# A change to a kernel

A Trainium2 kernel in raw Bass for eight cores. Each change is traced through the code before it is run; then its result is given, and at the end why.

## The inputs

From the reference program:

~~~python
D_MODEL = 1024
BATCH = 16
SEQ = 256
DEPTH = 4
DEC_BATCH = 4
DEC_SEQ = 2048
PAST_LEN = 512
GRID_W = 64
N_MIXERS = 2
N_CONV_LAYERS = (DEPTH + 1) // 2
N_NA_LAYERS = DEPTH // 2
CONV_WIDTH = D_MODEL
CONV_K = 31
N_HEADS = 16
HEAD_DIM = D_MODEL // N_HEADS
NA_WIDTH = N_HEADS * HEAD_DIM
NA_ROW_WIN = 8
NA_COL_WIN = 16
Q_BLOCK = 128
EPS = 1e-6
NEG_INF = -1e30
def setup_inputs(seed: int = 0) -> dict:
    key = jax.random.key(seed)
    ks = jax.random.split(key, 20)
    f32 = jnp.float32
    nrm = lambda k, shape, s: jax.random.normal(k, shape, f32) * s
    return {
        'x_prompt': nrm(ks[0], (BATCH, SEQ, D_MODEL), 1.0),
        'x_sample': nrm(ks[1], (DEC_BATCH, DEC_SEQ, D_MODEL), 1.0),
        'c': nrm(ks[2], (DEC_BATCH, D_MODEL), 1.0),
        'cache_k': nrm(ks[3], (DEC_BATCH, N_NA_LAYERS, PAST_LEN, N_HEADS, HEAD_DIM), 1.0),
        'cache_v': nrm(ks[4], (DEC_BATCH, N_NA_LAYERS, PAST_LEN, N_HEADS, HEAD_DIM), 1.0),
        'c_ctx': nrm(ks[5], (D_MODEL,), 1.0),
        'norm_g': 1.0 + nrm(ks[6], (DEPTH, D_MODEL), 0.02),
        'ada_w': nrm(ks[7], (DEPTH, D_MODEL, 3 * D_MODEL), 0.5 * D_MODEL ** -0.5),
        'ada_b': nrm(ks[8], (DEPTH, 3 * D_MODEL), 0.02),
        'conv_w_in': nrm(ks[9], (N_CONV_LAYERS, D_MODEL, 3 * CONV_WIDTH), D_MODEL ** -0.5),
        'conv_dw_w': nrm(ks[10], (N_CONV_LAYERS, CONV_K, CONV_WIDTH), CONV_K ** -0.5),
        'conv_dw_b': nrm(ks[11], (N_CONV_LAYERS, CONV_WIDTH), 0.02),
        'conv_ln_g': 1.0 + nrm(ks[12], (N_CONV_LAYERS, CONV_WIDTH), 0.02),
        'conv_ln_b': nrm(ks[13], (N_CONV_LAYERS, CONV_WIDTH), 0.02),
        'conv_w_out': nrm(ks[14], (N_CONV_LAYERS, CONV_WIDTH, D_MODEL), CONV_WIDTH ** -0.5),
        'na_w_in': nrm(ks[15], (N_NA_LAYERS, D_MODEL, 4 * NA_WIDTH), D_MODEL ** -0.5),
        'na_rpb': nrm(ks[16], (N_NA_LAYERS, N_HEADS, 2 * NA_ROW_WIN - 1, 2 * NA_COL_WIN - 1), 0.1),
        'na_w_out': nrm(ks[17], (N_NA_LAYERS, NA_WIDTH, D_MODEL), NA_WIDTH ** -0.5),
        'final_g': 1.0 + nrm(ks[18], (D_MODEL,), 0.02),
    }
~~~

## The kernel

This version passes the check below. Parts that the changes do not touch are left out, as marked.

~~~python
import numpy as np
from collections import defaultdict
from contextlib import ExitStack
import concourse.bass as bass
import concourse.mybir as mybir
from concourse.bass_utils import run_bass_kernel_spmd
F32 = mybir.dt.float32
BF16 = mybir.dt.bfloat16
ALU = mybir.AluOpType
AF = mybir.ActivationFunctionType
AX = mybir.AxisListType
NCORES = 8
DEPTH = 4
D = 1024
NCH = 8
GW = 64
TP = 512
SEQ = 256
CK = 31
PAST = 512
NEG = -30000.0
EPS = 1e-6
class Tally:
    def __init__(self, nc, stack, known):
        self.nc, self.stack, self.known = nc, stack, known
        self.sems, self.count, self.at = {}, defaultdict(int), {}
    def sem(self, kind):
        if kind not in self.sems:
            self.sems[kind] = self.stack.enter_context(self.nc.semaphore("s_" + kind))
        return self.sems[kind]
    def mark(self, kind, *event, by=1):
        self.count[kind] += by
        self.at[(kind, *event)] = self.count[kind]
        return self.sem(kind), by
    def need(self, kind, *event):
        return self.sem(kind), self.known[(kind, *event)]
class Once:
    def __init__(self, eng):
        self.eng, self.seen = eng, {}
    def wait_ge(self, sem, value):
        if value > self.seen.get(sem.name, 0):
            self.seen[sem.name] = value
            self.eng.wait_ge(sem, value)
SPAN = [1584, 1568, 1296, 1280, 1024]
T0 = [0, 512, 1024, 1296, 0]
TEND = [512, 1024, 1296, 1584, 512]
LAG = 5
NU4 = 5
def tiles(l):
    return [ti for ti in range(4) if T0[ti] < SPAN[l]] + [4]
def width(l, ti):
    return 512 if ti == 4 else min(TEND[ti], SPAN[l]) - T0[ti]
def units_of(l):
    out = [("p", p, qb) for p in range(2) for qb in range(SEQ // 64)]
    out += [("s", i, cb) for i in range(SPAN[l + 1] // 256) for cb in range(4)]
    if SPAN[l + 1] % 256:
        out.append(("x", SPAN[l + 1] // 256, 0))
    return out
UNITS = {l: units_of(l) for l in (1, 3)}
def local_keys(unit):
    return SEQ if unit[0] == "p" or unit[1] == 0 else 384
def v_quads(l):
    ng = SPAN[l] // 256
    out = [[(w, g) for g in range(4)] for w in (0, 3)]
    out.append([(w, g) for w in (0, 3) for g in range(4, ng)])
    if SPAN[l] % 256:
        out.append([(2, None)])
    out.append([(4, b) for b in range(4)])
    return out
def spread_norm(l, ti):
    return l in (0, DEPTH) or ti == 4
def work_order():
    order = []
    add = order.append
    ada_items = [("ada", 0, b) for b in range(8, 12)] + [("ada", l, b) for l in range(1, DEPTH) for b in range(12)]
    ada_at = {"load": 0, "use": 0}
    def ada_load():
        if ada_at["load"] < len(ada_items):
            add(("adaload",) + ada_items[ada_at["load"]][1:])
            ada_at["load"] += 1
    def ada_step(at_once=True):
        late = []
        if ada_at["use"] < len(ada_items):
            it = ada_items[ada_at["use"]]
            ada_at["use"] += 1
            add(it)
            ada_load()
            late.append(("adasum",) + it[1:])
            if it[2] == 11 and it[1] > 0:
                late.append(("amod", it[1]))
        if at_once:
            order.extend(late)
        return late
    def ada_until(l):
        while ada_at["use"] < len(ada_items) and ada_items[ada_at["use"]][1] <= l:
            ada_step()
    def mods(l, ti):
        return [("mod" if l < DEPTH else "fin", l, ti, c) for c in range(NCH)]
    def conv_a(l, before, behind):
        j = l // 2
        tl = tiles(l)
        seq = [(n, ti) for n in range(NCH) for ti in tl]
        slast = tl[-2]
        due = []
        if l > 0:
            add(("upad", l))
        add(("taps", l, 0))
        add(("taps", l, 1))
        add(("wz", l, 0))
        for k in range(len(seq) + LAG + 1):
            if k < len(seq):
                n, ti = seq[k]
                order.extend(before.get(k, []))
                add(("ab", l, n, ti))
                order.extend(behind.get(k, []))
                while due and due[0][0] <= k:
                    add(due.pop(0)[1])
                add(("uout", l, n, ti))
                if ti == 4:
                    due.append((k + 2, ("u4", l, n, 4)))
                    if n + 2 < NCH:
                        add(("cab", l, n + 2))
                else:
                    if ti > 0:
                        due.append((k + 2, ("u4", l, n, ti - 1)))
                    if ti == slast:
                        due.append((k + 2, ("u4", l, n, ti)))
            else:
                while due:
                    add(due.pop(0)[1])
            if 0 <= k - LAG - 1:
                add(("lsum", l) + seq[k - LAG - 1])
            if 0 <= k - LAG < len(seq):
                n, ti = seq[k - LAG]
                add(("conv", l, n, ti))
                if ti == 4 and n + 2 < NCH:
                    add(("taps", l, n + 2))
            if k >= 4 and k % 4 == 0:
                ada_step()
        add(("wz", l, 1))
        ada_until(l)
    def stat(l, ti, c):
        out = [("sq", l, ti, c)]
        if c >= 2:
            out.append(("sqm", l, ti, c - 2))
        if c == NCH - 1:
            out += [("sqm", l, ti, c - 1), ("sqm", l, ti, c), ("rstd", l, ti)]
        return out
    def phase_b(l):
        tl = tiles(l + 1)
        conv = l % 2 == 0
        if conv:
            for ti in tl:
                add(("lnstat", l, ti))
            add(("lnfill", l, tl[0]))
            add(("wo", l, 0))
            add(("wo", l, 1))
            add(("nwp", l + 1, 0))
        left, gates = [], []
        for i, ti in enumerate(tl + [None]):
            late = 3 if ti is not None else 0
            for s in range(NCH + late):
                if ti is not None and s < NCH:
                    add(("z", l, ti, s))
                    if conv and i == 0 and s in (0, 2):
                        add(("spread", l, tl[s // 2]))
                    if conv and i == 0 and s == 3:
                        add(("lnfill", l, tl[1]))
                    if i >= 2 and s == 0 and l + 1 == DEPTH:
                        add(("rspread", DEPTH, tl[i - 2]))
                    gates.append(("gate", l, ti, s))
                    if i == 1 and conv and s % 2 == 1:
                        ada_step()
                if len(gates) > 1 or ti is None or s >= NCH:
                    order.extend(gates[:1])
                    gates = gates[1:]
                m = s - late
                if i > 0 and m >= 0:
                    prev = tl[i - 1]
                    add(("out", l, prev, m))
                    if ti is None and m == 0 and l + 1 == DEPTH:
                        add(("rspread", DEPTH, tl[i - 2]))
                    if m >= 2:
                        order.extend(stat(l + 1, prev, m - 2))
                    if left:
                        add(left.pop(0))
                    if m == NCH - 1:
                        order.extend(stat(l + 1, prev, NCH - 2) + stat(l + 1, prev, NCH - 1))
            if conv and i + 2 < len(tl):
                add(("lnread", l, tl[i + 2]))
            if i == 1:
                ada_until(l + 1)
            if i > 0:
                left = mods(l + 1, tl[i - 1])
            if i == 1 and l == 1:
                add(("cab", l + 1, 0))
            if ti == tl[-1] and l == 1:
                add(("cab", l + 1, 1))
        if l + 1 == DEPTH:
            add(("rspread", DEPTH, tl[-1]))
        return left
    def proj(l, n):
        out = []
        for ti in tiles(l)[:-1]:
            out.append(("k", l, n, ti))
            if ti in tiles(l + 1):
                out.append(("q", l, n, ti))
        out += [("v", l, n, i) for i in range(len(v_quads(l)) - 1)]
        out.append(("vwin", l, n))
        return out, [("k", l, n, 4), ("q", l, n, 4), ("v", l, n, len(v_quads(l)) - 1)]
    def na_a(l, tail):
        nu = len(UNITS[l])
        if l == 1:
            add(("tapsin", l))
        add(("qpad", l))
        add(("nwp", l, 1))
        add(("ctx", l, 0))
        own, prompt = proj(l, 0)
        def whole(item):
            if item[0] in "qkv":
                add(("ph", l, item, 0))
                add(("ph", l, item, 1))
            add(item)
        whole(own[0])
        add(("rspread", l, 4))
        for it in own[1:3]:
            whole(it)
        order.extend(tail)
        for it in own[3:] + prompt:
            whole(it)
        every = [(n, u) for n in range(NCH) for u in range(nu)]
        last = len(every)
        def unit(what, k):
            if 0 <= k < last:
                add((what, l) + every[k])
        halves, late, late_sums = {}, [], []
        for k in range(-2, last + 6):
            n, u = every[k] if 0 <= k < last else (None, None)
            if u == 4 and n + 1 < NCH:
                own, prompt = proj(l, n + 1)
                work = own[:5] + prompt + own[5:-1]
                steps = [4, 4, 5, 5, 6, 6, 7, 7] + list(range(8, 8 + 2 * len(work)))
                halves = {}
                for x, it in enumerate(work):
                    for h in range(2):
                        halves.setdefault(steps[2 * x + h], []).append((it, h))
            if u == 5 and n + 1 < NCH:
                add(("ctx", l, n + 1))
                if n + 2 < NCH:
                    add(("nwp", l, n + 2))
            if u == 5 and n == NCH - 1:
                add(("wz", l, 0))
            if u == 12 and n == NCH - 1:
                add(("wz", l, 1))
            unit("qk", k + 2)
            unit("pt", k)
            unit("ot", k - 4)
            unit("pv", k - 2)
            unit("max", k + 1)
            unit("ptcopy", k - 1)
            unit("gout", k - 5)
            unit("onorm", k - 3)
            for it in late_sums:
                add(it)
            late_sums = []
            for it in late:
                add(it)
            late = []
            unit("exp", k + 1)
            for it, h in halves.pop(u, []):
                add(("ph", l, it, h))
                if h == 1:
                    late.append(it)
                    if it == own[-2]:
                        late.append(own[-1])
            if u in (0, 3):
                late_sums = ada_step(False)
        add(("wo", l, 0))
        add(("wo", l, 1))
        ada_until(l + 1)
    for b in range(8):
        add(("adaload", 0, b))
    add(("cab", 0, 0))
    for ti in (1, 2, 3):
        add(("xload", 0, ti))
    add(("cab", 0, 1))
    add(("xload", 0, 4))
    ada_load()
    ada_load()
    add(("upad", 0))
    tl = tiles(0)
    def stats(*which):
        return [it for ti in which for c in range(NCH) for it in stat(0, ti, c)]
    order.extend(stats(0))
    for b in range(8):
        add(("ada", 0, b))
        add(("adasum", 0, b))
    add(("amod", 0))
    before = {k: mods(0, ti) for k, ti in enumerate(tl)}
    before[0] = [("rspread", 0, 0)] + before[0]
    behind = {0: stats(1) + [("rspread", 0, 1)] + stats(2), 1: [("rspread", 0, 2)] + stats(3),
              2: [("rspread", 0, 3)] + stats(4), 3: [("rspread", 0, 4)]}
    for l in range(DEPTH):
        if l % 2 == 0:
            conv_a(l, before, behind)
        else:
            na_a(l, left)
        left = phase_b(l)
        before, behind = {2: left}, {0: [("rspread", l + 1, 4)]}
    order.extend(left)
    return order
def bank_plan(order):
    plan, freed = {}, {}
    ring = defaultdict(int)
    def take(b, *event):
        before = freed.get(b)
        freed[b] = event
        return b, before
    def turn(banks, *event):
        ring[banks] += 1
        return take(banks[ring[banks] % len(banks)], *event)
    for it in order:
        what, l = it[0], it[1]
        key = it[1:]
        if what == "ada":
            plan[it] = [take(7, "mods", *key)]
        elif what == "sqm" and it[3] == 0:
            plan[it] = [take(7, "cmp", l, it[2])]
        elif what == "sqm":
            plan[it] = [(7, None)]
        elif what == "ab":
            plan[it] = [turn((0, 1, 2, 3), "u", *key), turn((0, 1, 2, 3), "u", *key)]
        elif what == "conv":
            plan[it] = [turn((4, 5), "lsq", *key)]
        elif what == "lsum":
            plan[it] = [take(6, "ln_var", l, tiles(l + 1)[-1])] if it[2:] == (0, tiles(l)[0]) else [(6, None)]
        elif what == "z":
            plan[it] = [turn((0, 1, 2), "zgate", *key)]
        elif what == "rspread":
            plan[it] = [take(4 + tiles(0).index(it[2]) % 2 if l == 0 else 6, "scaled", *key, NCH - 1)]
        elif what == "spread":
            plan[it] = [take(b, "lnb_fill", *key) for b in ((3, 4) if it[2] == tiles(l + 1)[0] else (5, 7))]
        elif what == "out":
            plan[it] = [turn((3, 4, 5), "x", *key)]
        elif what in ("q", "k", "v"):
            event = {"q": "qt", "k": "kout" if it[3] == 4 else "kt", "v": "vout" if it[3] == len(v_quads(l)) - 1 else "v"}[what]
            event = (event,) + key
            if what == "v" and v_quads(l)[it[3]][0][0] == 2:
                event = ("vx",) + key[:2]
            plan[it] = [turn((0, 1, 2, 3, 4, 5, 7), *event) if it[2] == 0 else take(7, *event)]
        elif what == "qk":
            b = 2 * ((it[2] * len(UNITS[l]) + it[3]) % 2)
            plan[it] = [take(b, "p", *key), take(b + 1, "p", *key)]
        elif what == "pt":
            plan[it] = [take(4 + (it[2] * len(UNITS[l]) + it[3]) % 2, "ptc", *key)]
        elif what == "pv":
            plan[it] = [take(6, "onorm", *key)]
        elif what == "ot":
            b, before = take(4 + (it[2] * len(UNITS[l]) + it[3]) % 2, "attended", *key)
            plan[it] = [(b, before if before[0] == "attended" else None)]
    return plan
NT = 4
NTR = 2
def slot_plan(order):
    plan, freed, at = {}, {}, 0
    tr_plan, tr_freed, tr_at = {}, {}, 0
    zg_plan, zg_freed, zg_at = {}, {}, 0
    def take(*event):
        nonlocal at
        t, at = at % NT, at + 1
        before = freed.get(t)
        freed[t] = (event[0] + str(t),) + event[1:] if event[0].endswith("_out") else event
        return t, before
    for it in order:
        what, key = it[0], it[1:]
        if what == "mod":
            plan[it] = [take("h", *key)]
        elif what == "fin":
            plan[it] = [take("y_out", *key)]
        elif what == "ab":
            plan[it] = [take("u", *key)]
        elif what == "z" and it[1] % 2 == 0:
            plan[it] = [take("gated", *key)]
            zg_plan[it] = zg_at % 4, zg_freed.get(zg_at % 4)
            zg_freed[zg_at % 4] = ("gated",) + key
            zg_at += 1
        elif what == "z":
            plan[it] = [take("gated", *key)]
        elif what == "k" and it[3] == 4:
            plan[it] = [take("k_out", *key)]
        elif what == "v" and it[3] == len(v_quads(it[1])) - 1:
            plan[it] = [take("v_out", *key)]
        elif what == "rstd" and not spread_norm(*key):
            l, ti = key
            t, tr_at = tr_at % NTR, tr_at + 1
            tr_plan[key] = (t, tr_freed.get(t))
            tr_freed[t] = ("scaled", l, ti, NCH - 1)
    return plan, tr_plan, zg_plan
def build_program(known):
    nc = bass.Bass("TRN2", target_bir_lowering=False)
    order = work_order()
    plan = bank_plan(order)
    temps, tr_slot, zg_slot = slot_plan(order)
    def din(name, shape):
        return nc.dram_tensor(name, list(shape), F32, kind="ExternalInput").ap()
    def dout(name, shape):
        return nc.dram_tensor(name, list(shape), F32, kind="ExternalOutput").ap()
    xt_d = {ti: din("x%d" % ti, [128, NCH, width(0, ti)]) for ti in range(4)}
    xt_d[4] = din("xp", [128, NCH, TP])
    cvec_d = din("cvec", [128, NCH, 2])
    pv_d = din("pv", [128, 11, NCH])
    adab_d = din("adab", [128, 4, 24])
    taps_d = din("taps", [128, 2, NCH, 32])
    ckT_d = din("ckT", [2, D, PAST])
    cv_d = din("cv", [2, PAST, D])
    tm_d = din("tm", [2, 8, 128, 1920])
    ident_d = din("ident", [128, 128])
    half_d = din("half", [128, 32])
    ada_w_d = din("ada_w", [4, 12, 128, NCH, 256])
    cab_d = din("cab", [16, 128, NCH, 256])
    cz_d = din("cz", [2, 2, 128, NCH, 512])
    cwout_d = din("conv_w_out", [2, 2, 128, NCH, 512])
    nwp_d = din("nwp", [16, 128, NCH, 384])
    nz_d = din("nz", [2, 2, 128, NCH, 512])
    nwout_d = din("na_w_out", [2, 2, 128, NCH, 512])
    ysT_d = dout("ysT", [D, SPAN[4]])
    ypT_d = dout("ypT", [D, TP])
    nkT_d = dout("nkT", [2, D, TP])
    nv_d = dout("nv", [2, TP, D])
    us_d = nc.dram_tensor("us", [2, NCH, 128, 15 + SPAN[0]], BF16, kind="Internal").ap()
    up_d = nc.dram_tensor("up", [2, NCH, 128, 558], BF16, kind="Internal").ap()
    rs_d = nc.dram_tensor("rs", [DEPTH + 1, 5, 512], F32, kind="Internal").ap()
    ms_d = nc.dram_tensor("ms", [2, 5, 1024], F32, kind="Internal").ap()
    with ExitStack() as st:
        T = Tally(nc, st, known)
        mark, need = T.mark, T.need
        place = {"at": 16512}
        def sb(name, shape, dt, at=None):
            n = -(-int(np.prod(shape[1:])) * (4 if dt == F32 else 2) // 32) * 32
            if at is None:
                at, place["at"] = place["at"], place["at"] + n
            assert at + n <= 229368
            return nc.alloc_sbuf_tensor_at(name, list(shape), dt, offset=at)
        XT = {ti: sb("X%d" % ti, [128, NCH, TEND[ti] - T0[ti]], F32) for ti in (0, 1, 2, 4)}
        HS = sb("HS", [128, NCH, SPAN[0]], BF16)
        HP = sb("HP", [128, NCH, TP], BF16)
        g_at = place["at"]
        GT = {ti: sb("G%d" % ti, [128, NCH, min(TEND[ti], SPAN[1]) - T0[ti]], BF16) for ti in (0, 1, 2, 4)}
        IDB = sb("IDB", [128, 128], BF16)
        IDF = sb("IDF", [128, 128], F32)
        HALF = sb("HALF", [128, 32], BF16)
        ONES = sb("ONES", [128, 1], BF16)
        POWS = sb("POWS", [128, 8], F32)
        CV = sb("CV", [128, NCH, 2], F32)
        SCT = sb("SCT", [128, NCH, 2], BF16)
        PV = sb("PVEC", [128, 11, NCH], F32)
        ADAB = sb("ADAB", [128, 4, 24], F32)
        TAPS = sb("TAPS", [128, NCH, 32], F32)
        MODS = sb("MODS", [128, 4, 2, 24], F32)
        AMOD = sb("AMOD", [128, 4, 2, NCH], F32)
        TT = [sb("T%d" % k, [128, 512], F32) for k in range(NT)]
        TR = [sb("TR%d" % k, [128, 512], F32) for k in range(NTR)]
        SQ = [sb("SQ%d" % k, [128, 512], BF16) for k in range(2)]
        LSQ = [sb("LSQ%d" % k, [128, 512], BF16) for k in range(2)]
        CMP = sb("CMP", [128, 5, 4], F32)
        RST = sb("RST", [128, 4], F32)
        MST = sb("MST", [128, 5, 2, 4], F32)
        ZG = [sb("ZG%d" % k, [128, 512], BF16) for k in range(2)] + LSQ
        ADAW = [sb("ADAW%d" % k, [128, NCH, 256], BF16) for k in range(2)]
        STS = sb("ST", [128, 8, 4], F32)
        ST = [STS[:, k, :] for k in range(8)]
        e_at = place["at"]
        XT[3] = sb("X3", [128, NCH, 288], F32)
        GT[3] = sb("G3", [128, NCH, 272], BF16)
        r_at = place["at"]
        ADA0 = [sb("ADA0_%d" % k, [128, NCH, 256], BF16, (g_at + 4096 * k) if k < 7 else r_at) for k in range(8)]
        WZ = {0: [sb("WZC%d" % k, [128, NCH, 512], BF16, r_at + 8192 * k) for k in range(2)],
              1: [sb("WZN%d" % k, [128, NCH, 512], BF16, r_at + 12416 * k) for k in range(2)]}
        WO = {0: [sb("WOC%d" % k, [128, NCH, 512], BF16, r_at + 16384 + 8192 * k) for k in range(2)],
              1: [sb("WON%d" % k, [128, NCH, 512], BF16, r_at + 21632 + 8192 * k) for k in range(2)]}
        CAB = [sb("CAB%d" % k, [128, NCH, 256], BF16, r_at + 8192 + 4096 * k) for k in range(2)]
        U4 = [sb("U4_%d" % k, [128, 4, 570], BF16, r_at + (16384 + 4576 * k if k < 4 else 43008)) for k in range(NU4)]
        UP = sb("UP", [128, 558], BF16, r_at + 34688)
        US0 = sb("US0", [128, 527], BF16, r_at + 35808)
        US = [sb("US%d" % k, [128, 512], BF16, r_at + 36864 + 1024 * k) for k in range(2)]
        DG = [sb("DG%d" % k, [128, 32, 32], BF16, r_at + 38912 + 2048 * k) for k in range(2)]
        LNB = [sb("LNB%d" % k, [128, 2 * 512], F32, r_at + 32768 + 4096 * k) for k in range(2)]
        NWP = [sb("NWP%d" % k, [128, NCH, 384], BF16, r_at + (41984, 15488)[k]) for k in range(2)]
        QT, KT, VW, QX = [], [], [], []
        for k in range(2):
            at = r_at + 21632 * k
            QT.append(sb("QT%d" % k, [128, 1280], BF16, at))
            KT.append(sb("KT%d" % k, [128, 1664], BF16, at + 2560))
            VW.append(sb("VW%d" % k, [128, 25, 128], BF16, at + 5888))
            QX.append(sb("QX%d" % k, [128, 64], BF16, at + 12288))
        QP = sb("QP", [128, TP], BF16, r_at + 12416)
        KP = sb("KP", [128, TP], BF16, r_at + 12416 + 1024)
        VP = sb("VP", [128, 4, 128], BF16, r_at + 12416 + 2048)
        KC = [sb("KC%d" % k, [128, PAST], BF16, r_at + 34048 + 2048 * k) for k in range(2)]
        VC = [sb("VC%d" % k, [128, 4, 128], BF16, r_at + 34048 + 2048 * k + 1024) for k in range(2)]
        TM = [sb("TM0", [128, 1920], BF16, r_at + 38144), sb("TM1", [128, 1920], BF16, e_at)]
        PB = [sb("P%d" % k, [128, 896], BF16, e_at + 3840 + 1792 * k) for k in range(3)]
        PT = [sb("PT%d" % k, [128, 7, 128], BF16, e_at + 9216 + 1792 * k) for k in range(2)]
        OS = [sb("OS%d" % k, [128, 64], BF16, e_at + 12800 + 128 * k) for k in range(4)]
        assert 12800 + 768 <= r_at - e_at and r_at + 48128 <= 229368
        PS = [st.enter_context(nc.psum_tensor("PS%d" % k, [128, 1024], F32)) for k in range(4)]
        def bank(b, n=512):
            return PS[b // 2][:, (b % 2) * 512:(b % 2) * 512 + n]
        def pt_bank(b):
            return bank(b).bitcast(BF16)
        def hid(ti, c, nt):
            return HP[:, c, :] if ti == 4 else HS[:, c, T0[ti]:T0[ti] + nt]
        def key_tokens(l, ti):
            return {0: (0, 512, 0), 1: (512, 512, 512), 2: (1024, 256, 1024), 3: (1296, 288, 1280)}[ti]
        def by_strip(ap):
            return ap.rearrange("p (g s r c) -> p g r s c", s=8, r=4, c=8)
        def by_row(ap):
            return ap.rearrange("p (g r s c) -> p g r s c", s=8, r=4, c=8)
        def h_pieces(l, ti, c, nt, src):
            if ti == 4 or l % 2 == 0:
                return [(hid(ti, c, nt), src)]
            m = nt // 256 * 256
            out = []
            if ti < 3:
                out += [(by_strip(HS[:, c, T0[ti] + g:T0[ti] + g + 256])[:, 0], by_row(src[:, g:g + 256])[:, 0]) for g in range(0, m, 256)]
            last = HS[:, c, 1296:1552].rearrange("p (s r c) -> p s r c", r=4, c=8)
            if ti == 2 and nt > m:
                out.append((HS[:, c, 1280:1296], src[:, 256:272]))
                out.append((last[:, 0:2, 0, :], src[:, 256:272].rearrange("p (s c) -> p s c", c=8)))
            if ti == 3:
                out.append((last[:, 2:8, 0, :], src[:, 0:48].rearrange("p (s c) -> p s c", c=8)))
                out.append((HS[:, c, 1296:1552].rearrange("p (s r c) -> p r s c", r=4, c=8)[:, 1:4], src[:, 48:240].rearrange("p (r s c) -> p r s c", r=3, c=8)))
                out.append((HS[:, c, 1552:1584], src[:, 240:272]))
            return out
        def row_pieces(l, ti, nt, dst, src):
            if ti == 4 or l % 2 == 0:
                return [(dst[:, 0:nt], src[:, 0:nt])]
            m = nt // 256 * 256
            out = [(by_row(dst[:, g:g + 256])[:, 0], by_strip(src[:, g:g + 256])[:, 0]) for g in range(0, m, 256)]
            return out + ([(dst[:, m:nt], src[:, m:nt])] if nt > m else [])
        def keys_of(unit):
            kind, i, cb = unit
            v = (0, 1, 1, 2)[cb]
            strip = (0, 1, 3, 4)[cb]
            return (strip, 0, 2, 1152 + 256 * v) if i == 0 else (strip, i - 1, 3, 384 * v)
        def chunks_of(n, unit):
            kind, i, cb = unit
            if kind == "p":
                return [(VP, 2 * i + x) for x in range(2)]
            out = [(VW[n % 2], 24 if g == 6 else 6 * cb + g) for g in range(max(i - 1, 0), i + 2)]
            return out + [(VC[n % 2], x) for x in range(4)]
        def key_count(unit):
            return local_keys(unit) + (0 if unit[0] == "p" else PAST)
        def slot_of(l, n, u):
            return n * len(UNITS[l]) + u
        def unit_at(l, k):
            return divmod(k, len(UNITS[l]))
        sq_order = [it[1:] for it in order if it[0] == "sq"]
        conv_order = [it[1:] for it in order if it[0] == "conv"]
        pow_order = [("rst" if it[0] == "rstd" else "mst",) + it[1:] for it in order if it[0] in ("rstd", "lnstat")]
        stat_order = [it[1:] for it in order if it[0] == "rstd"]
        def tile_before(l, ti):
            return tiles(l)[tiles(l).index(ti) - 1]
        def us_prev(l, n, ti):
            if ti == 3:
                return n, 1
            return n - 1, (3 if ti == 1 and 3 in tiles(l) else ti)
        def last_out(l):
            return l, tiles(l + 1)[-1], NCH - 1
        def q_pieces(ti, n, nt):
            if ti == 4:
                return [(0, 512, QP[:, :])]
            if nt == 272:
                return [(0, 256, QT[n % 2][:, 1024:1280]), (256, 272, QX[n % 2][:].rearrange("p (s r c) -> p s r c", s=2, c=8)[:, :, 0, :])]
            return [(0, nt, QT[n % 2][:, T0[ti]:T0[ti] + nt])]
        def tensor_program():
            pe, w = nc.tensor, Once(nc.tensor)
            def open_bank(it, x=0):
                b, emptied = plan[it][x]
                if emptied:
                    w.wait_ge(*need(*emptied))
                return b
            def token_sums(b, at, src, nt, c):
                for j in range(4):
                    ins = pe.matmul(bank(b)[0:nt // 4, at + j:at + j + 1], lhsT=src[:, j:nt:4], rhs=ONES[:],
                                    start=(c == 0 and j == 0), stop=(c == NCH - 1 and j == 3))
                return ins
            def project(b, wt, col, ti, nt, part=range(NCH)):
                for c in part:
                    ins = pe.matmul(bank(b, nt), lhsT=wt[:, c, col:col + 128], rhs=hid(ti, c, nt), start=(c == 0), stop=(c == NCH - 1))
                return ins
            w.wait_ge(*need("consts"))
            for it in order:
# ... lines 594 to 723 left out
                elif what == "qk":
                    _, l, n, u = it
                    unit = UNITS[l][u]
                    kind, i, cb = unit
                    b, s, nk = open_bank(it, 0), n % 2, local_keys(unit)
                    open_bank(it, 1)
                    if kind == "p":
                        w.wait_ge(*need("qt", l, n, 4))
                        w.wait_ge(*need("kt", l, n, 4))
                        for lo, tp in ((0, None), (64, (64, 64))):
                            ins = pe.matmul(bank(b)[lo:lo + 64, 512 - nk:512], lhsT=QP[lo:lo + 64, i * SEQ + cb * 64:i * SEQ + cb * 64 + 64],
                                            rhs=KP[lo:lo + 64, i * SEQ:i * SEQ + SEQ], start=True, stop=True, tile_position=tp)
                    else:
# ... lines 737 to 741 left out
                        q_of = [QX[s][lo:lo + 64, :] if kind == "x" else QT[s][lo:lo + 64, 256 * i + 64 * cb:256 * i + 64 * cb + 64] for lo in (0, 64)]
                        for lo, tp in ((0, None), (64, (64, 64))):
                            pe.matmul(bank(b)[lo:lo + 64, 512 - nk:512], lhsT=IDB[lo:lo + 64, lo:lo + 64], rhs=TM[s][lo:lo + 64, at:at + nk],
                                      start=True, stop=False, tile_position=tp)
                        for h, (lo, tp) in enumerate(((0, None), (64, (64, 64)))):
                            if kind == "x":
                                for x in range(ng):
                                    pe.matmul(bank(b)[lo:lo + 64, 128 + 128 * x:256 + 128 * x], lhsT=q_of[h], rhs=KT[s][lo:lo + 64, 256 * (g0 + x):256 * (g0 + x) + 128],
                                              start=False, stop=(x == ng - 1), tile_position=tp)
                            else:
                                k_of = KT[s][lo:lo + 64, 0:1536].rearrange("p (g k) -> p g k", k=256)[:, g0:g0 + ng, 32 * strip:32 * strip + 128]
                                pe.matmul(bank(b)[lo:lo + 64, 512 - nk:512], lhsT=q_of[h], rhs=k_of, start=False, stop=True, tile_position=tp)
                        for h, (lo, tp) in enumerate(((0, None), (64, (64, 64)))):
                            ins = pe.matmul(bank(b + 1)[lo:lo + 64, :], lhsT=q_of[h], rhs=KC[s][lo:lo + 64, :], start=True, stop=True, tile_position=tp)
                    ins.then_inc(*mark("s_ps", l, n, u))
                elif what == "pt":
                    _, l, n, u = it
                    k = slot_of(l, n, u)
                    chunks = chunks_of(n, UNITS[l][u])
                    w.wait_ge(*need("p", l, n, u))
                    b = open_bank(it)
# ... lines 763 to 765 left out
                elif what == "pv":
                    _, l, n, u = it
                    unit = UNITS[l][u]
                    k = slot_of(l, n, u)
                    chunks = chunks_of(n, unit)
                    if unit[0] == "p":
                        w.wait_ge(*need("vp", l, n))
                    else:
# ... lines 774 to 777 left out
                        w.wait_ge(*need("vc_in%d" % (n % 2), l, n))
                    w.wait_ge(*need("ptc", l, n, u))
                    b = open_bank(it)
                    for x, (vt, vb) in enumerate(chunks):
                        for lo in (0, 64):
                            ins = pe.matmul(bank(b)[lo:lo + 64, 0:64], lhsT=PT[k % 2][:, x, lo:lo + 64], rhs=vt[:, vb, lo:lo + 64],
                                            start=(x == 0), stop=(x == len(chunks) - 1), tile_position=((0, 64) if lo else None))
                    ins.then_inc(*mark("o_ps", l, n, u))
                elif what == "ot":
                    _, l, n, u = it
                    k = slot_of(l, n, u)
                    w.wait_ge(*need("onorm", l, n, u))
                    b = open_bank(it)
                    for lo, tp in ((0, None), (64, (64, 64))):
                        ins = pe.transpose(pt_bank(b)[lo:lo + 64, 896:960], OS[k % 4][lo:lo + 64, :], IDB[lo:lo + 64, lo:lo + 64], tile_position=tp)
                    ins.then_inc(*mark("ot_ps", l, n, u))
        def scalar_program():
            act, w = nc.scalar, Once(nc.scalar)
            def open_temp(it, x=0):
                t, emptied = temps[it][x]
                if emptied:
                    w.wait_ge(*need(*emptied))
                return TT[t]
# ... lines 801 to 803 left out
            for it in order:
# ... lines 805 to 917 left out
                elif what == "exp":
                    _, l, n, u = it
                    unit = UNITS[l][u]
                    k = slot_of(l, n, u)
                    nk = key_count(unit)
# ... lines 923 to 928 left out
        def vector_program():
            dve, w = nc.vector, Once(nc.vector)
            def open_temp(it, x=0):
                t, emptied = temps[it][x]
                if emptied:
                    w.wait_ge(*need(*emptied))
                return TT[t]
# ... lines 936 to 939 left out
            for it in order:
# ... lines 941 to 952 left out
                elif what == "rstd":
# ... lines 954 to 957 left out
                    if k >= 1:
                        w.wait_ge(*need("rst", *stat_order[k - 1]))
                    dve.tensor_scalar(out=CMP[0:q, 0, :], in0=bank(7)[0:q, 0:4], scalar1=EPS, scalar2=None, op0=ALU.add).then_inc(*mark("cmp", l, ti))
                elif what in ("mod", "fin"):
                    _, l, ti, c = it
# ... lines 963 to 1027 left out
                elif what == "gate":
# ... lines 1029 to 1035 left out
                    else:
                        w.wait_ge(*need("attended", l, NCH - 1, len(UNITS[l]) - 1))
                        left, right = GT[ti][:, n, 0:nt], TT[temps[z][0][0]]
                    dve.tensor_tensor(out=GT[ti][:, n, 0:nt], in0=left[:, :nt], in1=right[:, :nt], op=ALU.mult).then_inc(*mark("gated", l, ti, n))
# ... lines 1040 to 1046 left out
                elif what == "v" and v_quads(l)[it[3]][0][0] == 2:
# ... lines 1048 to 1051 left out
                    if n >= 2:
                        w.wait_ge(*need("o_ps", l, n - 2, len(UNITS[l]) - 1))
                    for s in range(4):
                        ins = dve.tensor_copy(out=VW[n % 2][32 * s:32 * s + 8, 24, :], in_=ps[32 * s:32 * s + 8, 0:128])
                    ins.then_inc(*mark("vx", l, n))
                elif what == "max":
                    _, l, n, u = it
                    unit = UNITS[l][u]
                    k = slot_of(l, n, u)
                    lo = 512 - local_keys(unit)
# ... lines 1062 to 1066 left out
                elif what == "ptcopy":
                    _, l, n, u = it
                    k = slot_of(l, n, u)
                    m = len(chunks_of(n, UNITS[l][u]))
                    w.wait_ge(*need("pt_ps", l, n, u))
                    if k >= 2:
                        w.wait_ge(*need("o_ps", l, *unit_at(l, k - 2)))
                    dve.tensor_copy(out=PT[k % 2][:, 0:m, :].rearrange("p m q -> p (m q)"),
                                    in_=pt_bank(4 + k % 2)[:, 0:128 * m]).then_inc(*mark("ptc", l, n, u))
                elif what == "gout":
                    _, l, n, u = it
                    kind, i, cb = UNITS[l][u]
                    w.wait_ge(*need("ot_ps", l, n, u))
                    ps = pt_bank(4 + slot_of(l, n, u) % 2)[:, 896:960]
# ... lines 1081 to 1085 left out
                    else:
                        rows = GT[i // 2][:, n, i % 2 * 256:i % 2 * 256 + 256].rearrange("p (r s c) -> p r s c", r=4, c=8)
                        ins = dve.tensor_copy(out=rows[:, :, 2 * cb:2 * cb + 2, :], in_=ps.rearrange("p (s r c) -> p r s c", r=4, c=8))
                    ins.then_inc(*mark("attended", l, n, u))
        def gpsimd_program():
            pool, w = nc.gpsimd, Once(nc.gpsimd)
            pool.dma_start(out=IDB[:], in_=ident_d).then_inc(*mark("idb", by=16))
            pool.dma_start(out=HALF[:], in_=half_d).then_inc(*mark("idb", by=16))
            for it in order:
# ... lines 1095 to 1107 left out
                elif what == "cab":
# ... lines 1109 to 1111 left out
                    elif l > 0 and n == 0:
                        w.wait_ge(*need("o_ps", l - 1, NCH - 2, len(UNITS[l - 1]) - 1))
                    elif l > 0:
                        w.wait_ge(*need("z_ps", l - 1, tiles(l)[-1], NCH - 1))
# ... lines 1116 to 1123 left out
                elif what == "taps":
# ... lines 1125 to 1129 left out
                    elif l > 0:
                        w.wait_ge(*need("max", l - 1, NCH - 1, len(UNITS[l - 1]) - 1))
                        w.wait_ge(*need("taps_in"))
                    pool.tensor_tensor(out=DG[n % 2][:], in0=HALF[:].unsqueeze(1).to_broadcast([128, 32, 32]),
                                       in1=TAPS[:, n, :].unsqueeze(2).to_broadcast([128, 32, 32]), op=ALU.mult).then_inc(*mark("taps", l, n))
                elif what == "wz":
# ... lines 1136 to 1144 left out
                    elif blk == 0:
                        w.wait_ge(*need("o_ps", l, NCH - 2, len(UNITS[l]) - 1))
                    else:
                        w.wait_ge(*need("v_ps", l, NCH - 1, len(v_quads(l)) - 1))
# ... lines 1149 to 1151 left out
                elif what == "wo":
# ... lines 1153 to 1155 left out
                    else:
                        w.wait_ge(*need("o_ps", l, NCH - 1, len(UNITS[l]) - 1))
                    src = cwout_d[l // 2] if l % 2 == 0 else nwout_d[l // 2]
                    pool.dma_start(out=WO[l % 2][blk][:], in_=src[blk]).then_inc(*mark("wo_in%d" % blk, l, by=16))
# ... lines 1160 to 1200 left out
                elif what == "ctx":
# ... lines 1202 to 1209 left out
                    else:
                        w.wait_ge(*need("max", l, n - 2, len(UNITS[l]) - 1))
                        w.wait_ge(*need("o_ps", l, n - 2, len(UNITS[l]) - 1))
                    pool.dma_start(out=KC[s][:], in_=ckT_d[l // 2, n * 128:(n + 1) * 128, :]).then_inc(*mark("kc_in%d" % s, l, n, by=16))
                    pool.dma_start(out=VC[s][:], in_=cv_d[l // 2].rearrange("(b p) f -> p b f", p=128)[:, :, n * 128:(n + 1) * 128]).then_inc(
# ... lines 1215 to 1221 left out
        def sync_program():
# ... lines 1223 to 1230 left out
            for it in order:
# ... lines 1232 to 1294 left out
                elif what == "vwin":
# ... lines 1296 to 1298 left out
                    if n >= 2:
                        w.wait_ge(*need("o_ps", l, n - 2, len(UNITS[l]) - 1))
                    elif n == 0:
                        w.wait_ge(*need("out_ps", *last_out(l - 1)))
# ... lines 1303 to 1334 left out
_NAMES = ["x_prompt", "x_sample", "c", "cache_k", "cache_v", "c_ctx", "norm_g", "ada_w", "ada_b",
          "conv_w_in", "conv_dw_w", "conv_dw_b", "conv_ln_g", "conv_ln_b", "conv_w_out",
          "na_w_in", "na_rpb", "na_w_out", "final_g"]
def _fm(v):
    return np.ascontiguousarray(np.asarray(v, np.float32).reshape(NCH, 128).T)
def _window_table(na_rpb, odd, q_group, k_group, groups):
    def strips(g, n, c0, s):
        g, s, r, c = np.meshgrid(4 * (g + np.arange(n)), c0 + 8 * np.arange(s), np.arange(4), np.arange(8), indexing="ij")
        return (g + r).reshape(-1), (s + c).reshape(-1)
    out = []
    for cb, c0 in ((0, 0), (1, 8), (3, 32)):
        qr, qc = (x[:, None] for x in strips(q_group, 1, 16 * cb, 2))
        kr, kc = (x[None, :] for x in strips(k_group, groups, c0, 4))
        if odd:
            qr, qc, kr, kc = 31 - qr, 63 - qc, 31 - kr, 63 - kc
# ... lines 1350 to 1354 left out
def _bias_tables(na_rpb, odd):
    t = np.concatenate([_window_table(na_rpb, odd, 2, 1, 3), _window_table(na_rpb, odd, 0, 0, 2)], axis=-1)
    return np.ascontiguousarray(t.reshape(2, 8, 128, 1920))
def _taps(dw, odd):
    w = np.zeros((2, 32, D), np.float32)
    w[:, :CK] = dw[:, ::-1] if odd else dw
    return np.ascontiguousarray(w.reshape(2, 8, 4, NCH, 4, 32).transpose(2, 5, 0, 3, 1, 4).reshape(128, 2, NCH, 32))
def _blocks(w, n):
    m, _, cols = w.shape
    return np.ascontiguousarray(w.reshape(m, NCH, 128, cols // n, n).transpose(0, 3, 2, 1, 4))
def _tile(x):
    return np.ascontiguousarray(x.T.reshape(NCH, 128, x.shape[0]).transpose(1, 0, 2))
def make_in_maps(inp):
# ... lines 1368 to 1374 left out
    half = np.ascontiguousarray(np.tile(0.5 * np.eye(32, dtype=np.float32), (4, 1)))
# ... lines 1376 to 1420 left out
_CACHE = {}
def program():
    known = build_program(defaultdict(lambda: 0))[1]
    return build_program(dict(known))[0]
def kernel(**inputs):
    if "nc" not in _CACHE:
        _CACHE["nc"] = program()
    nc = _CACHE["nc"]
    in_maps = make_in_maps(inputs)
    res = run_bass_kernel_spmd(nc, in_maps, core_ids=list(range(NCORES)))
    return assemble(res.results)
~~~

## The check

Each version is built for the chip and then run in the instruction-level simulator with its race detector on. The run must end, and the outputs must be finite and agree with the reference within bounds. A version can fail by a data race, a semaphore race, a deadlock, NaN or inf, wrong values, a read of memory that it has not written, or a refusal by the build. The simulator fills memory that was never written with NaN and refuses most reads of bytes that still belong to an earlier tile.

## Change 1, to the kernel above

~~~diff
--- before.py
+++ after.py
@@ -252,13 +252,12 @@
                 add(("wz", l, 0))
             if u == 12 and n == NCH - 1:
                 add(("wz", l, 1))
+            unit("ot", k - 4)
             unit("qk", k + 2)
-            unit("pt", k)
-            unit("ot", k - 4)
             unit("pv", k - 2)
+            unit("gout", k - 4)
             unit("max", k + 1)
             unit("ptcopy", k - 1)
-            unit("gout", k - 5)
             unit("onorm", k - 3)
             for it in late_sums:
                 add(it)
@@ -275,6 +274,7 @@
                         late.append(own[-1])
             if u in (0, 3):
                 late_sums = ada_step(False)
+            unit("pt", k)
         add(("wo", l, 0))
         add(("wo", l, 1))
         ada_until(l + 1)
@@ -352,12 +352,13 @@
             b = 2 * ((it[2] * len(UNITS[l]) + it[3]) % 2)
             plan[it] = [take(b, "p", *key), take(b + 1, "p", *key)]
         elif what == "pt":
-            plan[it] = [take(4 + (it[2] * len(UNITS[l]) + it[3]) % 2, "ptc", *key)]
+            b, before = take(4 + (it[2] * len(UNITS[l]) + it[3]) % 2, "ptc", *key)
+            plan[it] = [(b, before)]
         elif what == "pv":
             plan[it] = [take(6, "onorm", *key)]
         elif what == "ot":
             b, before = take(4 + (it[2] * len(UNITS[l]) + it[3]) % 2, "attended", *key)
-            plan[it] = [(b, before if before[0] == "attended" else None)]
+            plan[it] = [(b, before)]
     return plan
 NT = 4
 NTR = 2
~~~

### Trace

1. The diff, hunk by hunk.
   - Hunk 1: iteration k of the unit loop in `na_a` becomes ot(k-4), qk(k+2), pv(k-2), gout(k-4), max(k+1), ptcopy(k-1), onorm(k-3), then late work and exp(k+1). `gout` runs one iteration earlier.
   - Hunk 2: `unit("pt", k)` moves to the end, behind the `ph` halves and `ada`.
   - Hunk 3: `pt` keeps its wait, rewritten. `ot` takes its predecessor's event unconditionally. This touches banks 4 and 5 and the semaphores `ptc` and `attended`.

2. Bank ring by hand. Slot j uses bank 4 + j%2, so pt(k) and ot(k-4) share a bank. On bank 4 the `take` order is pt(0), pt(2), ot(0), pt(4), ot(2), pt(6).
   - pt(2) waits ptc(0), ot(0) waits ptc(2), pt(4) waits attended(0), ot(2) waits ptc(4).
   - pt(0) inherits the event of an earlier projection or output, as its place after them is kept.
   - At the tail, ot(last-4) waits ptc(last-2), ot(last-3) waits ptc(last-1), and ot(last-2) waits attended(last-4).
   - Is ptc(last-2) lost for ot(last-2)? No: the tensor queue already waited for it at ot(last-4). Every `before` is a tuple with a real mark.

3. Can PE overwrite bank data still being read? pt(4) waits only attended(0), not ptc(2). ot(0) just before it waited ptc(2) on the same queue, so ptcopy(2) has read columns 0:256. `gout` reads 896:960, and pt(4) waits for it. One owner at a time remains per bank, which also satisfies the bank-collision rule that the Trainium skill's PSUM page gives. The transposes do not accumulate, so cleared written-bits lose nothing.

4. Does the new ot wait close a cycle? Take k=10. PE needs ptc(8) and onorm(6) for ot(6).
   - ptcopy(8) is in DVE iteration 9, after gout(5) and max(10). gout(5) needs ot(5), the first PE item of iteration 9; max(10) concerns qk(10), iteration 8. ptcopy(8) needs pt(8), end of PE iteration 8, and o_ps(6), pv in iteration 8. All precede.
   - onorm(6) is in iteration 9 and consumes pv(6) of iteration 8. Its body is left out; whichever queue holds it, its slot lies after available work.

5. The rest of PE iteration 10. qk(12) takes banks 0 and 1, emptied by p(10), whose exp stands in iteration 9. pv(8) needs ptc(8) and onorm(7); onorm(7) is in iteration 10, but needs pv(7) of iteration 9. If DVE held it, gout(6), max(11) and ptcopy(9) ahead of it would need ot(6), qk(11), pt(9) and o_ps(7), all earlier on PE. pt(10) needs p(10) and attended(6); gout(6) heads DVE iteration 10 and needs ot(6), issued before. No cycle.

6. First trips. k=-2: qk(0). k=-1: qk(1), max(0), exp(0). k=0: qk(2), max(1), exp(1), pt(0), whose p(0) came at k=-1. k=1: ptcopy(0). k=2: pv(0). k=3: onorm(0). k=4: ot(0), gout(0). Each consumer follows its producer. The last gout, unit last-1, falls at k=last+3; the loop reaches last+5.

7. Does pt behind `ph` and `ada` block? Those use bank 7 once n=0 projections are done. A `ph` in iteration k waits for an evacuation listed no later than the late work of k, and before it DVE needs only ptcopy(k-1), whose pt ended PE iteration k-1. Relative order among `ph`, `ada`, late sums and evacuations is unchanged. Hence this closes.

8. Buffers. PB has three slots: exp(k+1) reuses the slot of pt(k-2), which is now at the end of iteration k-2, still earlier; its wait is in left-out scalar lines. pt(k) reads slot k%3, different from exp(k+1). PT: ptcopy(k-1) waits o_ps(k-3), from iteration k-1. OS has four slots: onorm(k-3) reuses that of ot(k-7), iteration k-3.

9. Other dependants. `gate` waits attended of the final unit, and marks stay in unit order, so the count is sound. DVE's write of GT by `gout` is one iteration earlier; its leading lines are partly left out, yet it still waits `ot_ps` for its unit. Weight and context reloads wait on `o_ps`, `max`, `v_ps`; the order of qk, pv and `ph` among themselves is unchanged, so no printed wait loses coverage. `out` in phase B on banks 4 and 5 still follows an attended event.

10. Weighing. No fault was found. The riskiest access is pt(k) overwriting bank 4 + k%2 just after ot(k-4); `plan[it] = [(b, before)]` closes it, with attended(k-4) for pt and ptc(k-2) for ot. The residual risk is in left-out `onorm` and `exp` waits. The forecast is a pass.

Verdict before the run: it passes the check (chance of passing: 93 in 100).

### Result

The version passed the check. It also gave the right result on a Trainium2 chip.

## Why change 1 passed

A near version failed with a data race:

~~~text
PsumBankConflict: PSUM bank conflict (core 0): PE WRITE(PS2) and the earlier DVE READ(PS2) both use PSUM bank 4, partitions 0-31, and nothing orders them: the earlier instruction is DVE instruction #321 and engine PE is only synchronized with DVE instructions through #320.
Prior Instruction I-29662 : DVE TensorCopy out=[dt.bfloat16@PT0_138_set:[[896, 128], [1, 256]]] in=[dt.bfloat16@PS2_set:[[2048, 128], [1, 256]]]  update:S[s_ptc]++1
[cut]
~~~

From that version to this one:

~~~diff
--- before.py
+++ after.py
@@ -253,10 +253,10 @@
             if u == 12 and n == NCH - 1:
                 add(("wz", l, 1))
+            unit("ot", k - 4)
             unit("qk", k + 2)
-            unit("ot", k - 4)
             unit("pv", k - 2)
+            unit("gout", k - 4)
             unit("max", k + 1)
             unit("ptcopy", k - 1)
-            unit("gout", k - 5)
             unit("onorm", k - 3)
             for it in late_sums:
@@ -353,13 +353,11 @@
             plan[it] = [take(b, "p", *key), take(b + 1, "p", *key)]
         elif what == "pt":
-            k = it[2] * len(UNITS[l]) + it[3]
-            before = take(40 + k % 2, "ptc", *key)[1]
-            plan[it] = [(4 + k % 2, before if k >= 2 else freed.get(4 + k % 2))]
+            b, before = take(4 + (it[2] * len(UNITS[l]) + it[3]) % 2, "ptc", *key)
+            plan[it] = [(b, before)]
         elif what == "pv":
             plan[it] = [take(6, "onorm", *key)]
         elif what == "ot":
-            k = it[2] * len(UNITS[l]) + it[3]
-            before = take(50 + k % 2, "attended", *key)[1]
-            plan[it] = [(4 + k % 2, before if k >= 2 else None)]
+            b, before = take(4 + (it[2] * len(UNITS[l]) + it[3]) % 2, "attended", *key)
+            plan[it] = [(b, before)]
     return plan
 NT = 4
~~~

Rule, from the code and the Trainium skill's PSUM page: two engines may not use one bank and quadrant at once, so a PE write into bank 4 or 5 must wait for the DVE read there.

With `pt` last in each iteration, bank 4 is used in the order `pt(2)`, `ot(0)`, `pt(4)`. `ot(0)` could most easily break it: `ptcopy(2)` may still be reading when `ot(0)` writes columns 896:960. In `ot`, `plan[it] = [(b, before)]` makes it wait for `ptc` of unit 2; `pt(4)` then waits for `attended` of unit 0.

The near version gave `pt` and `ot` separate chains, `take(40 + k % 2, ...)` and `take(50 + k % 2, ...)`, so `ot` never waited on `ptc`: with `before if k >= 2 else None`, units 0 and 1 had only the wait on `onorm`, and later units also `attended` of two units before. `pv(2)`, which waits for `ptc`, came after `ot(0)`. The message shows an unordered `PT0` copy of 256 columns, two chunks, hence a prompt unit, and `PT0` means an even slot. From unit 2 on, the `attended` wait covers the copy, because in that version `gout(k-2)` follows `ptcopy(k+2)` on DVE; that leaves `ot(0)` against `ptcopy(2)`.

Moving `gout(k - 4)` ahead matters too: left at `k - 5`, it would follow `ptcopy(k)`, which waits for `pt(k)`, which would wait for it (not run).

In the earlier kernel `ptcopy(k)` waited for `o_ps` of `k - 2`, and `pv(k-2)` followed `ot(k-4)` on PE.

The trace in hindsight. Steps 2 and 3 decided it: the recounted chain for bank 4 gives `ot(0)` the wait on `ptc(2)` and `pt(4)` the wait on `attended(0)`. Steps 4 and 5 rightly find no cycle.

Step 7 is false in "before it DVE needs only ptcopy(k-1)": `gout(k-4)` and `max(k+1)` also stand ahead of it, and both need PE work issued earlier (`ot(k-4)` in the same iteration, `qk(k+1)` one before).

Step 8's `k%3` slot of `pt` rests on left-out lines, and the engine of `onorm` in steps 4 and 5 was left open. The pass settles the doubts about `onorm` and `exp` waits for this check.

To carry over. When two producers share a PSUM bank and their order on PE changes, recompute each one's predecessor in the bank, and check that the consumer it waits for is not queued behind work that needs the waiting write.
